# A change to a kernel

A Trainium2 kernel in raw Bass. Each change is traced through the code before it is run; then its result is given, and at the end why.

## The inputs

From the reference program:

~~~python
D_MODEL = 1024
BATCH = 1
SEQ = 256
DEPTH = 2
GRID_W = 64
CTX_LEN = 256
N_MIXERS = 4
Q_BLOCK = 128
ROPE_BASE = 10000.0
EPS = 1e-6
ADA_CHUNKS = 6
RET_HEADS = 4
RET_DK = D_MODEL // RET_HEADS
RET_DV = 2 * RET_DK
RET_CHUNK = 128
DIFF_HEADS = 8
DIFF_DH = D_MODEL // (2 * DIFF_HEADS)
DIFF_DV = 2 * DIFF_DH
NA_HEADS = 16
NA_DH = D_MODEL // NA_HEADS
NA_WIN_H = 8
NA_WIN_W = 16
MLA_HEADS = 16
MLA_Q_RANK = 256
MLA_KV_RANK = 128
MLA_NOPE = 64
MLA_ROPE = 32
MLA_V = 64
MLA_QK = MLA_NOPE + MLA_ROPE
FFN_HIDDEN = -(-8 * D_MODEL // (3 * 256)) * 256
N_MIXERS_2 = 2
D_FF = 4 * D_MODEL
CONV_WIDTH = 31
CONV_DIM = D_MODEL
MLSTM_INNER = 2 * D_MODEL
MLSTM_HEADS = 4
MLSTM_HEAD_DIM = MLSTM_INNER // MLSTM_HEADS
QKV_CONV_WIDTH = 5
CHUNK = 128
N_A = (DEPTH + 1) // 2
N_B = DEPTH // 2
ALPHA = (2 * DEPTH) ** 0.25
BETA = (8 * DEPTH) ** -0.25
LN_EPS = 1e-5
_drawn_inputs = setup_inputs
def setup_inputs(seed=0):
    out = dict(first_inputs(seed))
    for name, value in second_inputs(seed + 1).items():
        if name != "x":
            out[name + "_2"] = value
    return out
def setup_inputs(seed=0):
    import zlib
    import numpy as np
    out = dict(_drawn_inputs(seed))
    spreads = {}
    factors = {'ret_norm_g': 8.0,
     'diff_q_norm_g': 8.0,
     'diff_k_norm_g': 8.0,
     'diff_lambda': 8.0,
     'diff_subln_g': 24.052,
     'ada_b_2': 2.995,
     'conv_b_pw1_2': 8.0,
     'conv_b_dw_2': 8.0,
     'conv_ln_g_2': 35.719,
     'conv_ln_b_2': 41.824,
     'conv_b_pw2_2': 22.635,
     'ml_b_conv_2': 8.0,
     'ml_b_o_2': 26.115,
     'ml_gn_g_2': 28.546,
     'ml_skip_2': 28.586}
    for name, (base, spread) in spreads.items():
        noise = np.random.default_rng([zlib.crc32(name.encode()), seed]).standard_normal(out[name].shape)
        drawn = base * np.exp(spread * noise) if base else spread * noise
        out[name] = __import__('jax').numpy.asarray(drawn.astype(out[name].dtype))
    for name, factor in factors.items():
        out[name] = (out[name] * factor).astype(out[name].dtype)
    return out
~~~

## The kernel

This version passes the check below. Parts that the changes do not touch are left out, as marked.

~~~python
import math
from contextlib import ExitStack
import numpy as np
import concourse.bass as bass
from concourse import mybir
P = 128
D = 1024
LAT = 256
CTX = 256
TOK = LAT + CTX
DC = D // P
GRID_W = 64
# ... lines 13 to 37 left out
PHASES = [("ret_qk", 16), ("ret_v", 16), ("ret_g", 16), ("ret_out", 16), ("ffn0_in", 44), ("ffn0_out", 22),
          ("diff_q", 8), ("diff_k", 8), ("diff_v", 8), ("diff_out", 8), ("ffn1_in", 44), ("ffn1_out", 22),
          ("pw1", 16), ("pw2", 8),
# ... lines 41 to 43 left out
FIRST = {}
_n = 0
for _name, _count in PHASES:
    FIRST[_name] = _n
# ... lines 48 to 52 left out
BANK_PHASES = [("ret_v", 4, 4), ("ret_out", 1, 8), ("ffn0_out", 1, 8), ("diff_out", 1, 8),
               ("ffn1_out", 1, 8), ("pw2", 1, 8), ("mlp0a_out", 1, 8), ("mlp0b_out", 1, 8), ("ml_v", 4, 4),
# ... lines 55 to 67 left out
SLOTS = 4
# ... lines 69 to 152 left out
def program(nc, weights, ada, c_rows_d, x_t, ctx2_t, vecs_d, consts_d, ret_rope_d, ret_decay_d, diff_tab_d, lam_d,
# ... lines 154 to 159 left out
    MUL, ADD, SUB, MAX, MIN = ALU.mult, ALU.add, ALU.subtract, ALU.max, ALU.min
    ctx = ExitStack()
    with ctx:
# ... lines 163 to 166 left out
        RAW = at("w_raw", [P, SLOTS, 1024], 0)
        WHI = at("w_hi", [P, SLOTS, 1024], 16 * K, F32R)
        WLO = at("w_lo", [P, SLOTS, 1024], 32 * K, F32R)
# ... lines 170 to 239 left out
                eng.wait_ge(S("tile_done"), FIRST[ph] + tile0 + DC // per)
# ... lines 241 to 324 left out
        def S(name):
            held = SHARED[name][0] if name in SHARED else name
            if held not in sems:
                sems[held] = ctx.enter_context(nc.semaphore(held))
            return sems[held]
# ... lines 330 to 373 left out
                eng.wait_ge(S("tile_done"), FIRST[ph] + COUNT[ph] // groups * (group + 1))
# ... lines 375 to 389 left out
        def _(sp):
# ... lines 391 to 396 left out
            for n in range(ADA_FIRST):
                if n == 4:
                    for s in range(LOOKAHEAD):
                        sp.dma_start(RAW[:, s, :], weights[s]).then_inc(raw_full[s], 16)
                sp.dma_start(ADA_RAW[:, n, :], ada[n]).then_inc(S(f"ada_first{n // 2}"), 16)
            sp.dma_start(RAW[:, LOOKAHEAD, :], weights[LOOKAHEAD]).then_inc(raw_full[LOOKAHEAD], 16)
# ... lines 403 to 416 left out
            def load_early_ada(ph, n_ada, g0, area, ahead=None):
                n0 = FIRST[ph] + SLOTS + LOOKAHEAD
                for t in range(COUNT[ph]):
# ... lines 420 to 422 left out
                    sp.wait_ge(S("w_lo_done"), t + (n0 + 1 - SLOTS))
                    sp.dma_start(RAW[:, slot, :], weights[t + n0]).then_inc(raw_full[slot], 16)
# ... lines 425 to 428 left out
            def conv_shifts(p, blocks=range(4)):
                slot = p % CONV_RING
                sp.wait_ge(S("pw1_a_free"), p + 1)
                if p >= CONV_RING:
                    sp.wait_ge(S("conv_pe_done"), p - CONV_RING + 1)
                for i in blocks:
                    sp.dma_start(CSHIFT[:, slot, i, :], conv_shifted_rows(p, i)).then_inc(S(f"conv_shifted{slot}"), 16)
            def load_phase(ph, n_ada=0, g0=0, area=None, goes_on=False, at_tile=0):
                n0 = FIRST[ph] + SLOTS + LOOKAHEAD + at_tile
                total = COUNT[ph] - at_tile - (SLOTS + LOOKAHEAD if ph == PHASES[-1][0] else 0)
                if ph == "ffn0_in" and not at_tile:
                    total = n_ada
                paired = n_ada if goes_on or not n_ada else n_ada - 4
                def step(t, s, with_ada):
                    slot = (n0 + s) % SLOTS
                    sp.wait_ge(S("w_lo_done"), t + (n0 + 1 - SLOTS))
                    sp.dma_start(RAW[:, slot, :], weights[t + n0]).then_inc(raw_full[slot], 16)
                    if with_ada:
                        sp.wait_ge(S("ada_used"), t + (g0 + 1))
                        load_ada(t + (g0 + 2), s % 2, area)
                tiles(sp, paired, 4, lambda t, i, s: step(t, s, True))
                for t in range(paired, n_ada):
                    step(t, t, t < n_ada - 2)
                tiles(sp, total - n_ada, 4, lambda t, i, s: step(t + n_ada, s + n_ada, False))
            for slot in range(2):
                load_ada(slot, slot, AREA_A)
            for n in range(SLOTS, SLOTS + LOOKAHEAD):
                sp.wait_ge(S("w_lo_done"), n + 1 - SLOTS)
                sp.dma_start(RAW[:, n % SLOTS, :], weights[n]).then_inc(raw_full[n % SLOTS], 16)
            load_phase("ret_qk", 16, 0, AREA_A, goes_on=True)
            sp.wait_ge(S("silu_c_done"), 2)
            sp.dma_start(c_spill, C_ROWS[:, :, :]).then_inc(S("stored"), 16)
            load_phase("ret_v", 16, 16, AREA_A)
            load_phase("ret_g")
            sp.wait_ge(S("stored"), 16)
            sp.wait_ge(S("ret_y_done"), 16)
            rows_and_ada(32, 1, AREA_B)
            def next_rows():
                sp.wait_ge(S("ret_y_lo_done"), 16)
                load_rows(1, AREA_G)
            load_early_ada("ret_out", 16, 32, AREA_B, next_rows)
            sp.wait_ge(S("x_upd"), DC)
            sp.dma_start(x_spill, X[:, :, :]).then_inc(S("stored"), 16)
            sp.wait_ge(S("stored"), 32)
            sp.wait_ge(S("ada_used"), 48)
            for slot in range(2):
                sp.wait_ge(S("raw_done"), DC + 4 + 2 * slot)
                load_ada(48 + slot, slot, AREA_G)
            load_phase("ffn0_in", 32, 48, AREA_G)
            rows_and_ada(80, 3, AREA_G)
            load_phase("ffn0_in", 12, 80, AREA_G, at_tile=32)
            sp.wait_ge(S("tile_done"), FIRST["ffn0_out"])
            rows_and_ada(92, 3, AREA_B)
            sp.dma_start(X[:, :, :], x_spill).then_inc(S("x_back"), 16)
            load_early_ada("ffn0_out", 22, 92, AREA_B)
            load_phase("diff_q")
            load_phase("diff_k")
            load_phase("diff_v")
            load_phase("diff_out")
            load_phase("ffn1_in")
            rows_and_ada(114, 3, AREA_E)
            load_phase("ffn1_out", 6, 114, AREA_E)
            first = FIRST["pw1"] + SLOTS + LOOKAHEAD
# ... lines 492 to 500 stand in the diff
            load_phase("mlp0a_out", 16, 136, AREA_F, goes_on=True)
            load_phase("mlp0b_in", 16, 152, AREA_F, goes_on=True)
            load_phase("mlp0b_out", 8, 168, AREA_F)
            for ph, _ in PHASES[PHASES.index(("up", 64)):]:
                load_phase(ph)
            for t in range(2):
                for half in range(2):
                    sp.wait_ge(S("tok_out"), N("tok_out", 2 * t + half + 1))
                    sp.dma_start(out_d[:, t, half, :], ZTOK[:, t, half, :]).then_inc(S("stored"), 16)
            sp.wait_ge(S("stored"), 32 + 4 * 16)
        @block.gpsimd
        def _(pool):
            pool.wait_ge(S("h_lo_done"), 4)
            pool.dma_start(ROPE[:, :, :, :], ret_rope_d).then_inc(S("rope_in"), 16)
            for t in range(16):
                if t == 4:
                    pool.dma_start(TMP[:, 0:1024], ret_decay_d[:, 0:2, :].rearrange("p a n -> p (a n)")).then_inc(S("decay_in"), 16)
                    pool.dma_start(TMP[:, 1024:2048], ret_decay_d[:, 4:6, :].rearrange("p a n -> p (a n)"))\
                        .then_inc(S("decay_in"), 16)
                pool.wait_ge(S("qk_lat"), t + 1)
                pool.tensor_tensor(QK[:, t, 0:LAT], QK[:, t, 0:LAT], tmp(4)[:, t % 2 * LAT:(t % 2 + 1) * LAT], ADD)\
                    .then_inc(S("qk_rope_done"), 1)
            pool.wait_ge(S("tile_done"), FIRST["ffn0_out"] + COUNT["ffn0_out"])
            pool.dma_start(DTAB[:, :], diff_tab_d).then_inc(S("diff_tab_in"), 16)
            pool.dma_start(DLAM[:, :], lam_d).then_inc(S("diff_tab_in"), 16)
            own = Chain(pool, S("pool_own"))
            pool.wait_ge(S("dtok_tab"), 2)
            for g in range(3):
                for i in range(4):
                    pool.wait_ge(S("dtok_row"), 4 * g + i + 1)
                    if g and i == 0:
                        pool.wait_ge(S("dtok_turn"), 4 * g)
                    if g == 0:
                        table = DGTAB[:, 0, i // 2, 0:64]
                    elif i < 2:
                        table = DGTAB[:, 1, i, 0:64]
                    else:
                        table = DTAB[:, 384:448]
                    pool.tensor_tensor(by_map(DXC[:, i, :]), by_map(DXR[:, i, :]),
                                       table.unsqueeze(1).broadcast_to([P, 8, DIFF_DH]), MUL).then_inc(S("dtok_cos"), 1)
            pool.wait_ge(S("h_lo_done"), 3 * DC)
            pool.dma_start(X[:, :, LAT:TOK], ctx2_t).then_inc(S("x_in"), 16)
            pool.dma_start(CTAB[:, :], conv_tab_d).then_inc(S("conv_tab_in"), 16)
            for a in range(2 * DIFF_HEADS):
                pool.wait_ge(S("d_inverse"), N("d_inverse", a + 1))
                pool.tensor_scalar(D_MIX[:, a:a + 1], D_S0[:, a:a + 1], D_R1[:, a:a + 1], DCOL[:, 0:1], MUL, MUL)\
# ... lines 547 to 557 stand in the diff
                    def tile(t, i, s, done=done):
                        pool.wait_ge(S("m_sq_done"), t + (done + 1))
                        pool.wait_ge(S("m_hi_done"), t + (done + 1))
                        pool.tensor_tensor(mlo[:, t, 0:T], tmp(s % 2, T), mhi[:, t, 0:T].bitcast(F32), SUB)\
                            .then_inc(S("mlp_free"), 1)
                    tiles(pool, COUNT[ph], 8, tile)
            relu_lo(0, TOK)
            pool.wait_ge(S("h_lo_done"), 7 * DC)
            pool.dma_start(X[:, 0:3, LAT:TOK], w_gate_d).then_inc(S("ml_tables_in"), 16)
            pool.wait_ge(S("z_free"), MLC)
            pool.dma_start(z_spill, MZ[:, :, :]).then_inc(S("z_spilled"), 16)
            for g in range(4):
                pool.wait_ge(S("vt_tr"), 4 * g + 1)
                if g:
                    pool.wait_ge(S("v_spilled"), 16 * g)
                part = slice(512 * g, 512 * (g + 1))
                pool.dma_start(v_spill[:, :, part], MV[:, :, part]).then_inc(S("v_spilled"), 16)
            pool.wait_ge(S("v_spilled"), 64)
            pool.wait_ge(S("gate_mm"), 16)
            pool.dma_start(BO[:, :], b_o_d).then_inc(S("ml_tables_in"), 16)
            for g in range(4):
                pool.wait_ge(S("o_done"), 4 * (g + 1))
                pool.dma_start(o_spill[:, :, 1024 * g:1024 * (g + 1)], MOG[:, g % 2, :, :])\
                    .then_inc(S(f"o_spilled{g % 2}"), 16)
            pool.wait_ge(S("xcl_done"), N("xcl_done", 1))
            pool.dma_start(xc_spill, XC[:, :, 0:LAT]).then_inc(S("xcl_spilled"), 16)
            pool.wait_ge(S("xcl_spilled"), N("xcl_spilled", 16))
            pool.dma_start(ROWS[0:36, R_SEL, :], sel_d).then_inc(S("sel_in"), 16)
            pool.wait_ge(S("rows_done"), 1)
            pool.dma_start(tmp(4)[:, 256:512], consts_d[2:4].rearrange("a p n -> p a n")).then_inc(S("tri_in"), 16)
            pool.wait_ge(S("tile_done"), FIRST["ml_q"] + COUNT["ml_q"])
            pool.wait_ge(S("v_spilled"), 64)
            pool.dma_start(MV2[:, :, :], v_spill).then_inc(S("v_back"), 16)
            pool.wait_ge(S("rb_copy"), 8)
            for g in range(2):
                pool.wait_ge(S(f"o_spilled{g}"), 32)
            pool.wait_ge(S("ml_cols_copy"), 1)
            for h in range(ML_HEADS):
                if h == 1:
                    pool.wait_ge(S("head_done"), 2)
                elif h == 3:
                    pool.wait_ge(S("head_done"), 4)
                pool.dma_start(MO2(h)[:, :, :, :], o_by_head[:, :, :, h, :])\
                    .then_inc(S("o_third_back" if h == 2 else "o_back"), 16)
            pool.dma_start(XCL[:, :, :], xc_spill).then_inc(S("xcl_back"), 16)
            pool.wait_ge(S("ml_scores_done"), ML_HEADS)
            pool.dma_start(MZ2[:, :, :], z_spill).then_inc(S("z_back"), 16)
            for c in range(MLC):
                pool.wait_ge(S("ml_y_hi"), c + 1)
                pool.tensor_tensor(MYLO[:, c, :], tmp(c % 4, LAT), MYHI[:, c, :].bitcast(F32), SUB)\
                    .then_inc(S("ml_y_lo"), 1)
            pool.wait_ge(S("ml_y_raw"), MLC)
            pool.dma_start(LNROWS[:, :, :], ln_rows_d).then_inc(S("ln_rows_in"), 16)
            relu_lo(1, LAT)
        @block.tensor
        def _(pe):
# ... lines 614 to 618 left out
            def w(slot, a, n):
                return WHI[:, slot, a:a + n], WLO[:, slot, a:a + n]
# ... lines 621 to 631 left out
            def turn_over(n, bank):
                for _ in range(n):
                    mm(PS[bank][:, 0:256], ONES[:, :], VECS[:, 0:256], start=True, stop=True)
            def half_rows(g0, banks, m, j, between):
                for s in range(LOOKAHEAD):
                    pe.wait_ge(S("w_lo_done"), g0 + s + 1)
# ... lines 638 to 649 left out
                            last.then_inc(S("tile_done"), 1)
            def half_cols(ph, hi, lo, ready, ready_base, bank_left, j, tail, steps, opening=0):
                g0, n = FIRST[ph], COUNT[ph]
                for st, cols in STREAMS:
                    for k in range(opening):
                        pe.wait_ge(S("w_lo_done"), g0 + k + 1)
# ... lines 656 to 660 left out
                            last.then_inc(S("tile_done"), 1)
                ready_base = ready_base + opening
                for k in range(opening, n - tail):
                    slot = (g0 + k) % SLOTS
                    pe.wait_ge(S("w_lo_done"), g0 + k + 1)
# ... lines 666 to 673 left out
                    last.then_inc(S("tile_done"), 1)
                pe.wait_ge(S("w_lo_done"), g0 + n)
# ... lines 676 to 691 left out
                        last.then_inc(S("tile_done"), tail)
# ... lines 693 to 731 left out
            def gemm_rows(ph, T, m, free, body=8, granted=0, upd0=None, half=None, ahead=LOOKAHEAD,
# ... lines 733 to 736 left out
                def tile(t, i, s):
                    slot, bank = (g0 + s) % SLOTS, s % 8
                    pe.wait_ge(S("w_lo_done"), t + (g0 + 1))
# ... lines 740 to 744 left out
                    last.then_inc(S("tile_done"), 1)
                for s in range(ahead):
                    if half is None and not lows_by_chunk:
                        pe.wait_ge(S("w_lo_done"), g0 + s + 1)
# ... lines 749 to 758 left out
                            last.then_inc(S("tile_done"), 1)
# ... lines 760 to 772 left out
            def gemm_cols(ph, T, hi, lo, ready, ready_base, bank_left=None):
                g0, n = FIRST[ph], COUNT[ph]
                for k in range(n):
                    slot = (g0 + k) % SLOTS
                    pe.wait_ge(S("w_lo_done"), g0 + k + 1)
# ... lines 778 to 785 left out
                    last.then_inc(S("tile_done"), 1)
            def gemm_tokens(ph, group, n_k, hi, lo, n_t, bank0, first_wait, between):
                g0 = FIRST[ph] + group * n_k
                for k in range(n_k):
                    slot = (g0 + k) % SLOTS
                    pe.wait_ge(S("w_lo_done"), g0 + k + 1)
# ... lines 792 to 800 left out
                    last.then_inc(S("tile_done"), 1)
# ... lines 802 to 823 left out
            turn_over(4, 3)
# ... lines 825 to 839 left out
            turn_over(1, 3)
            first_columns(0)
            turn_over(5, 3)
# ... lines 843 to 851 left out
            for g in range(4):
                for k in range(DC):
                    tile = FIRST["ret_v"] + 4 * g + k // 2
                    if k % 2 == 0:
                        pe.wait_ge(S("w_lo_done"), tile + 1)
# ... lines 857 to 867 left out
                        last.then_inc(S("tile_done"), 1)
# ... lines 869 to 905 left out
            turn_over(2, 3)
# ... lines 907 to 923 left out
            turn_over(2, 2)
# ... lines 925 to 929 left out
            def d_products(g, chunk, between):
                ph, tile0, per = D_TILES[g]
                for k in range(DC):
                    tile = FIRST[ph] + tile0 + k // per
                    if k % per == 0:
                        pe.wait_ge(S("w_lo_done"), tile + 1)
# ... lines 936 to 945 left out
                        last.then_inc(S("tile_done"), 1)
# ... lines 947 to 990 left out
            turn_over(3, 2)
# ... lines 992 to 1032 left out
            def do_out(k, banks):
                slot = (FIRST["diff_out"] + k) % SLOTS
                pe.wait_ge(S("w_lo_done"), FIRST["diff_out"] + k + 1)
# ... lines 1036 to 1042 left out
                    last.then_inc(S("tile_done"), 1)
# ... lines 1044 to 1063 left out
            turn_over(7, 1)
# ... lines 1065 to 1069 left out
            gemm_cols("ffn1_out", LAT, FHI1, FLO1, "f_lo_done", FFN_C)
            def pw1_bank(t):
                return 3 * (t // 2 % 2) + t % 2
            def conv_bank(p):
                return 3 * (p % 2) + 2
            def pw1_tile(t):
                pe.wait_ge(S("w_lo_done"), FIRST["pw1"] + t + 1)
                if t >= 4:
                    pe.wait_ge(S("pw1_a_free" if t % 2 else "pw1_gate_free"), t // 2 - 1)
                for k in range(DC):
                    last = split_mm(PS[pw1_bank(t)][:, :], w((FIRST["pw1"] + t) % SLOTS, k * P, P),
                                    (HHI[:, k, :], HLO[:, k, :]), k == 0, k == DC - 1)
                last.then_inc(S("tile_done"), 1)
            def conv_taps(p):
                if p >= 2:
                    pe.wait_ge(S("conv_z_done"), p - 1)
                if p in (0, DC - 1):
                    turn_over(6 if p == 0 else 4, conv_bank(p))
                pe.wait_ge(S("conv_sets_done"), N("conv_sets_done", p + 1))
                shifted = f"conv_shifted{p % CONV_RING}"
                pe.wait_ge(S(shifted), N(shifted, 64 * (p // CONV_RING + 1)))
                for n in range(PE_SETS[p]):
                    for i in range(4):
                        out = PS[conv_bank(p)][32 * i:32 * i + 32, :].rearrange("p (r w) -> p r w", w=GRID_W)
                        last = mm(out, CSETS[:, 4 * p + n, i, :], conv_rows(CSHIFT[:, :, i, :], p, CONV_SHIFTS * n),
                                  start=n == 0, stop=n == PE_SETS[p] - 1)
                last.then_inc(S("conv_pe_done"), 1)
            def conv_feature_sum(c):
                pe.wait_ge(S("conv_z_done"), c + 1)
                last = mm(PS[6][:, :], ONES[:, :], CZ[:, c, :], start=c == 0, stop=c == DC - 1)
                if c == DC - 1:
                    last.then_inc(S("ln_sum_done"), 1)
            def opening_part(s, k, cols):
                return split_mm(PS[pw1_bank(s)][:, cols], w((FIRST["pw1"] + s) % SLOTS, k * P, P),
                                (HHI[:, k, cols], HLO[:, k, cols]), k == 0, k == DC - 1)
            for s in range(2):
                pe.wait_ge(S("w_lo_done"), FIRST["pw1"] + s + 1)
                pe.wait_ge(S("x_upd"), 24 + s + 1)
                for k in range(DC):
                    opening_part(s, k, C_COLS)
            for k in range(DC):
                pe.wait_ge(S("h_lo_done"), 4 * DC + k + 1)
                for s in range(2):
                    last = opening_part(s, k, L_COLS)
                    if k == DC - 1:
                        last.then_inc(S("tile_done"), 1)
            for t in range(2, 16):
                pw1_tile(t)
                if t % 2 and t < 13:
                    conv_taps(t // 2 - 1)
                elif t >= 6 and t % 2 == 0:
                    conv_feature_sum(t // 2 - 3)
            conv_taps(DC - 3)
            conv_taps(DC - 2)
# ... lines 1124 to 1130 stand in the diff
                pe.wait_ge(S("sq_done"), sq_at(4) + i + 1)
                mm(PS[CZ_BANKS[i // DC]][:, L_COLS], ONES[:, :], cz_square(i), start=i % DC == 0, stop=i % DC == DC - 1)\
                    .then_inc(S("sq_used"), 1)
            turn_over(6, 0)
            pe.wait_ge(S("std_done"), std_at(4) + 2)
            half_cols("pw2", HHI, HLO, "cz_lo_done", 0, None, 2, 2, lambda i: ln_steps(i, 2, 32), opening=OPENING)
            def tok_block(ph, hi, lo, half, s, t, stop):
                n_half = COUNT[ph] // 2
                slot = (FIRST[ph] + n_half * half + s) % SLOTS
                tok = slice(t * P, (t + 1) * P)
                for kk in range(2):
                    k = 2 * s + kk
                    last = split_mm(PS[2 * t + half][:, :], (hi[:, k, tok], lo[:, k, tok]),
                                    w(slot, 512 * kk, 512), k == 0, stop and kk == 1)
                return last
            def out_tokens(relu0, free0):
                g0, n_half = FIRST["mlp1_out"], MLP_HALF_C
                def block(half, s, t):
                    return tok_block("mlp1_out", MHI1, MLO1, half, s, t, s == n_half - 1)
                for half in range(2):
                    tail = 0 if half == 0 else LOOKAHEAD
                    for s in range(n_half - tail):
                        pe.wait_ge(S("w_lo_done"), g0 + n_half * half + s + 1)
                        if half == 0:
                            pe.wait_ge(S("mlp_free"), free0 + 2 * s + 2)
                        for t in range(2):
                            if s == 0:
                                pe.wait_ge(S("m_relu_done"), relu0 + 2 * t + half + 1)
                            last = block(half, s, t)
                        last.then_inc(S("tile_done"), 1)
                for s in range(n_half - LOOKAHEAD, n_half):
                    pe.wait_ge(S("w_lo_done"), g0 + n_half + s + 1)
                    last = block(1, s, 0)
                last.then_inc(S("y_tok"), 1)
                for s in range(n_half - LOOKAHEAD, n_half):
                    last = block(1, s, 1)
                last.then_inc(S("y_tok"), 1)
            def turn_normed():
                for t in range(2):
                    turn_over(2 + 2 * t, 0)
                    pe.wait_ge(S("zn_dve"), N("zn_dve", t + 1))
                    pe.wait_ge(S("zn_act"), N("zn_act", t + 1))
                    for c in range(DC):
                        last = nc.tensor.transpose(PS[4 + 2 * t + c // 4][:, c % 4 * P:(c % 4 + 1) * P],
                                                   ZD[:, t, c // 4, c % 4 * P:(c % 4 + 1) * P], IDENT[:, :])
                        if c % 4 == 3:
                            last.then_inc(S("zn_turned"), 1)
            def mlp(j, T, q, m, xbase):
                if j:
                    turn_normed()
                    turn_over(3, 0)
                mhi, mlo = (MHI, MLO) if j == 0 else (MHI1, MLO1)
                for n, (ph_in, ph_out, done) in enumerate(MLP_PARTS[j]):
                    before = done + 8 * (2 * j + n)
# ... lines 1185 to 1207 left out
            for n in range(LOOKAHEAD, COUNT["up"]):
# ... lines 1209 to 1212 left out
                if kind == "g":
# ... lines 1214 to 1216 left out
                    pe.wait_ge(S("w_lo_done"), g0 + n + 2)
# ... lines 1218 to 1221 left out
                            last.then_inc(S("tile_done"), 1)
                else:
                    pe.wait_ge(S("w_lo_done"), g0 + n + 1)
# ... lines 1225 to 1229 left out
                last.then_inc(S("tile_done"), 1)
            def quarter(ph, g, ready, free, between):
                of_keys = ph == "ml_k"
                for k in range(MLC):
                    tile = FIRST[ph] + 8 * g + k // 2
                    if k % 2 == 0:
                        pe.wait_ge(S("w_lo_done"), tile + 1)
# ... lines 1237 to 1250 left out
                        last.then_inc(S("tile_done"), 1)
# ... lines 1252 to 1366 left out
            for o in range(MLC):
# ... lines 1368 to 1373 left out
                for half in range(2):
                    n = 2 * o + half
                    tile = FIRST["ml_q"] + n
                    pe.wait_ge(S("w_lo_done"), tile + 1)
# ... lines 1378 to 1382 left out
                    last.then_inc(S("tile_done"), 1)
# ... lines 1384 to 1446 left out
            for s in range(n_half):
                for f in range(4 + 2 * s, min(6 + 2 * s, MLC)):
                    turn_h(f)
                pe.wait_ge(S("w_lo_done"), g0 + s + 1)
# ... lines 1451 to 1455 left out
                last.then_inc(S("tile_done"), 1)
# ... lines 1457 to 1463 left out
            for s in range(n_half - 2):
                pe.wait_ge(S("w_lo_done"), g0 + n_half + s + 1)
                for t in range(2):
                    last = down_block(1, s, t)
                last.then_inc(S("tile_done"), 1)
            for s in range(n_half - 2, n_half):
                pe.wait_ge(S("w_lo_done"), g0 + n_half + s + 1)
# ... lines 1471 to 1473 left out
                down_block(1, s, 1).then_inc(S("tile_done"), 1)
            mlp(1, LAT, 7, 7, 32 + 8 + 16)
        @block.scalar
        def _(act):
# ... lines 1478 to 1480 left out
            def hi(n, slot, first=False):
                act.wait_ge(raw_full[slot], raw_full_value(n, slot))
                if not first:
                    act.wait_ge(S("tile_done"), n - LOOKAHEAD)
                f(WHI[:, slot, :], RAW[:, slot, :], ACT.Copy).then_inc(S("w_hi_done"), 1)
# ... lines 1486 to 1488 left out
            def whole_ahead(ph, t):
# ... lines 1490 to 1492 left out
                act.wait_ge(S("tile_done"), n - LOOKAHEAD)
                f(WFULL[:, slot, 0:512], RAW[:, slot, 0:512], ACT.Copy).then_inc(S("w_hi_done"), 1)
# ... lines 1495 to 1635 left out
                act.wait_ge(S("tile_done"), t + (FIRST["ret_g"] + 1))
# ... lines 1637 to 1640 left out
            act.wait_ge(S("tile_done"), 15 + (FIRST["ret_g"] + 1))
# ... lines 1642 to 1721 left out
                        act.wait_ge(S("tile_done"), t + (FIRST[ph] + 1))
# ... lines 1723 to 1838 left out
            for t in range(16):
                p = t // 2
                hi_ahead("pw1", t, t)
                if t % 2 == 0:
                    act.wait_ge(S("tile_done"), FIRST["pw1"] + t + 1)
                    if p >= 2:
                        act.wait_ge(S("pw1_a_free"), p - 1)
                    f(tmp(3 + p % 2), PS[3 * (p % 2)][:, :], ACT.Sigmoid, bias=vec("b_pw1", 8 + p))\
                        .then_inc(S("pw1_gate_free"), 1)
# ... lines 1848 to 1871 left out
            hi_ahead("pw2", 0, 0)
# ... lines 1873 to 1885 left out
            for t in range(1, COUNT["pw2"] - 1):
                hi_ahead("pw2", t, t)
            def mlp(j, T, q, m, ln):
                if j == 0:
                    ln_halves("pw2", q, m, 2, ln, fused_shift)
# ... lines 1891 to 1902 left out
                        act.wait_ge(S("tile_done"), t + (FIRST[ph] + 1))
# ... lines 1904 to 1932 left out
                    act.wait_ge(S("tile_done"), FIRST["up"] + n + 1)
                    f(XMHI[:, t, :], PS[t % 4][:, :], ACT.Copy).then_inc(S("up_hi_done"), 1)
                elif kind == "z":
                    act.wait_ge(S("tile_done"), FIRST["up"] + n + 1)
# ... lines 1937 to 1956 left out
            act.wait_ge(S("tile_done"), FIRST["ml_v"])
# ... lines 1958 to 1972 left out
                act.wait_ge(S("tile_done"), FIRST["ml_o"] + 48 + k + 1)
# ... lines 1974 to 1999 left out
                act.wait_ge(S("tile_done"), FIRST["ml_k"] + 24 + n + 1)
# ... lines 2001 to 2110 left out
        def _(dve):
            V = nc.vector
            own = Chain(dve, S("dve_own"))
            def lo(n, slot):
                dve.wait_ge(S("w_hi_done"), n + 1)
                V.tensor_tensor(WLO[:, slot, :], RAW[:, slot, :], WHI[:, slot, :].bitcast(F32), SUB)\
                    .then_inc(S("w_lo_done"), 1)
            def lo_ahead(ph, t, s):
                n0 = FIRST[ph] + LOOKAHEAD
                lo(t + n0, (n0 + s) % SLOTS)
            def whole_ahead(ph, t):
                n = t + FIRST[ph] + LOOKAHEAD
                slot = n % SLOTS
                dve.wait_ge(S("w_hi_done"), n + 1)
                V.tensor_copy(WFULL[:, slot, 512:1024], RAW[:, slot, 512:1024]).then_inc(S("w_lo_done"), 1)
# ... lines 2126 to 2173 left out
            def modulate(m, T, scale, shift, normed=True, weight_low=None):
                for c in range(DC + 1):
# ... lines 2176 to 2186 left out
                    if g >= 0:
                        dve.wait_ge(S("h_hi_done"), m * DC + g + 1)
                        for st, cols in streams(T):
                            low = HLO[:, g, cols] if T == TOK else HHI[:, g, C_COLS]
                            last = V.scalar_tensor_tensor(low, hbuf(g)[:, cols], shift(g, st),
                                                          HHI[:, g, cols].bitcast(F32), ADD, SUB)
# ... lines 2193 to 2211 left out
                        dve.wait_ge(S("tile_done"), FIRST[ph] + COUNT[ph] - tail)
# ... lines 2213 to 2227 left out
                    dve.wait_ge(S("tile_done"), FIRST[ph] + COUNT[ph])
# ... lines 2229 to 2240 left out
            def lat_lo(c, j, shift):
                dve.wait_ge(S("lat_hi"), N("lat_hi", DC * j + c + 1))
                V.scalar_tensor_tensor(HLO[:, c, L_COLS], hbuf(c)[:, L_COLS], shift(c, 0),
                                       HHI[:, c, L_COLS].bitcast(F32), ADD, SUB).then_inc(S("lat_lo"), 1)
            def ctx_modulate(m, scale, shift, low=None):
                for c in range(DC + 1):
# ... lines 2247 to 2252 left out
                    if g >= 0:
                        dve.wait_ge(S("h_hi_done"), m * DC + g + 1)
                        V.scalar_tensor_tensor(HLO[:, g, C_COLS], hbuf(g)[:, C_COLS], shift(g, 1),
                                               HHI[:, g, C_COLS].bitcast(F32), ADD, SUB).then_inc(S("h_lo_done"), 1)
# ... lines 2257 to 2282 left out
            def ln_halves(ph, q, m, j, ln, layer, gate, scale, shift):
# ... lines 2284 to 2293 left out
                for c in range(DC):
                    V.tensor_tensor(X[:, c, L_COLS], X[:, c, L_COLS], tmp(2)[:, L_COLS], SUB).then_inc(S("lat_centered"), 1)
# ... lines 2296 to 2310 left out
                for c in range(DC):
                    V.tensor_tensor(X[:, c, C_COLS], X[:, c, C_COLS], tmp(2)[:, C_COLS], SUB).then_inc(S("z_centered"), 1)
# ... lines 2313 to 2320 left out
            def log_sigmoid(q, x, a, e, u, l, t1, out, weights=None):
# ... lines 2322 to 2328 left out
                own(V.tensor_tensor(e, e, t1, SUB))
# ... lines 2330 to 2340 left out
                own(V.tensor_tensor(out, a, e, SUB))
# ... lines 2342 to 2378 left out
            def first_low(k):
                cols = slice(k * P, (k + 1) * P)
                if k == 0:
                    dve.wait_ge(S("w_hi_done"), LOOKAHEAD)
                last = V.tensor_tensor(WLO[:, 0:LOOKAHEAD, cols], RAW[:, 0:LOOKAHEAD, cols],
                                       WHI[:, 0:LOOKAHEAD, cols].bitcast(F32), SUB)
                if k == DC - 1:
                    last.then_inc(S("w_lo_done"), LOOKAHEAD)
            for g in range(ADA_GROUPS):
# ... lines 2388 to 2394 left out
                for c in (2 * g, 2 * g + 1):
# ... lines 2396 to 2398 left out
                    V.tensor_tensor(HLO[:, c, :], hbuf(c), HHI[:, c, :].bitcast(F32), SUB).then_inc(S("h_lo_done"), 1)
            dve.wait_ge(S("silu_c_done"), 2)
            dve.wait_ge(S("rope_in"), 16)
            dve.wait_ge(S("w_lo_done"), LOOKAHEAD)
# ... lines 2403 to 2407 left out
                dve.wait_ge(S("tile_done"), FIRST["ret_qk"] + t + 1)
# ... lines 2409 to 2472 left out
            def ret_lo(c):
                dve.wait_ge(S("ret_y_hi_done"), c + 1)
                V.tensor_tensor(YLO[:, c, :], RG[:, c, :], YHI[:, c, :].bitcast(F32), SUB)\
# ... lines 2476 to 2516 left out
            def ffn(layer, T, q, m, x0):
# ... lines 2518 to 2524 left out
                def tile(t, i, s, t0=0):
                    p = i * 4 + (s // 2 + t0 // 2)
                    raw, gate = tmp(s // 2 % 2, T), tmp(3 + s // 2 % 2, T)
                    if layer == 1:
                        dve.wait_ge(S("tile_done"), t + (FIRST[ph] + 1))
# ... lines 2530 to 2540 left out
                        V.tensor_tensor(flo[:, p, 0:T], raw, fhi[:, p, 0:T].bitcast(F32), SUB)\
# ... lines 2542 to 2545 left out
                    if s % 2:
                        dve.wait_ge(S("tile_done"), t + (FIRST[ph] + t0 + 1))
# ... lines 2548 to 2550 left out
                        V.tensor_tensor(flo[:, p, 0:T], raw, fhi[:, p, 0:T].bitcast(F32), SUB)\
# ... lines 2552 to 2562 left out
                else:
# ... lines 2564 to 2567 left out
                    for t in range(FFN_C):
# ... lines 2569 to 2581 left out
                        if 1 <= c <= DC:
                            dve.wait_ge(S("c4_hi"), N("c4_hi", c))
                            V.scalar_tensor_tensor(HLO[:, c - 1, C_COLS], hbuf(c - 1)[:, C_COLS], shift(c - 1, 1),
                                                   HHI[:, c - 1, C_COLS].bitcast(F32), ADD, SUB)
                    def lat_low(c):
                        dve.wait_ge(S("h_hi_done"), 4 * DC + c + 1)
                        V.scalar_tensor_tensor(HLO[:, c, L_COLS], hbuf(c)[:, L_COLS], shift(c, 0),
                                               HHI[:, c, L_COLS].bitcast(F32), ADD, SUB).then_inc(S("h_lo_done"), 1)
# ... lines 2590 to 2663 left out
            own(V.tensor_tensor(DCOL[:, 0:1], DCOL[:, 3:4], DCOL[:, 2:3], SUB))
# ... lines 2665 to 2689 left out
            def d_head_rstd(i, cols):
                dve.wait_ge(S("d_std"), N("d_std", i + 1))
                own(V.reciprocal(D_RSTD[:, cols], D_VAR[:, cols]))
            for n in range(23, 26):
                d_low(n)
            for u in range(2):
                for m in range(2):
                    d_maximum(u, m)
            d_inverse(0)
            d_probs(0)
            d_low(26)
            v_copies(4)
            for u in range(2, 17):
                if u < 16:
                    d_maximum(u, 0)
                d_inverse(u - 1)
                if u < 16:
                    d_maximum(u, 1)
                d_probs(u - 1)
                if u == 16:
                    V.scalar_tensor_tensor(D_EPS, D_S0, EPS, D_S0, MUL, MUL)
                if u >= 6 and u % 2 == 0:
                    d_head_sum((u - 6) // 2)
            d_head_var(6, slice(0, 12))
            d_head_rstd(0, slice(0, 12))
            def do_scale(h):
                for n in (2 * h, 2 * h + 1):
                    last = V.tensor_scalar(DO[:, n, :], DO[:, n, :], D_RSTD[:, n:n + 1], None, MUL)
                last.then_inc(S("d_scaled"), 1)
            def do_lo(i):
                bank, heads = DO_TURNS[i]
                n = len(heads)
                part = slice(heads[0], heads[0] + n)
                dve.wait_ge(S("do_hi_done"), i + 1)
                V.scalar_tensor_tensor(DOLO[:, part, :].rearrange("p h n -> p (h n)"), PS[bank][:, 0:n * LAT],
                                       DCOL[:, 1:2], DOHI[:, part, :].rearrange("p h n -> p (h n)").bitcast(F32),
                                       MUL, SUB).then_inc(S("do_lo_done"), n)
            for h in range(4):
                do_scale(h)
            d_head_sum(6)
            do_lo(0)
            d_head_sum(7)
            d_head_var(8, slice(12, 16))
            do_lo(1)
            for h in range(4, 6):
                do_scale(h)
            d_head_rstd(1, slice(12, 16))
            for h in range(6, 8):
                do_scale(h)
            for i in range(2, 5):
                do_lo(i)
            weights_only("diff_out", less=1)
            residual("diff_out", LAT, 1, 2, 16)
            last_weight("diff_out")
# ... lines 2744 to 2749 stand in the diff
                edge = GRID_W - CONV_PAD
                V.scalar_tensor_tensor(rows[:, :, CONV_PAD:CONV_PAD + GRID_W], a, vec("b_pw1", p), g, ADD, MUL)
                V.scalar_tensor_tensor(rows[:, CONV_ROWS:CONV_ALL - 1, CONV_PAD + GRID_W:CONV_PITCH],
                                       a[:, CONV_ROWS + 1:CONV_ALL, 0:CONV_PAD], vec("b_pw1", p),
                                       g[:, CONV_ROWS + 1:CONV_ALL, 0:CONV_PAD], ADD, MUL)
                V.scalar_tensor_tensor(rows[:, CONV_ROWS + 1:CONV_ALL, 0:CONV_PAD],
                                       a[:, CONV_ROWS:CONV_ALL - 1, edge:GRID_W], vec("b_pw1", p),
                                       g[:, CONV_ROWS:CONV_ALL - 1, edge:GRID_W], ADD, MUL)\
                    .then_inc(S("pw1_a_free"), 1)
                dve.wait_ge(S("pw1_a_free"), p + 1)
            lo_ahead("pw1", 0, 0)
            lo_ahead("pw1", 1, 1)
            dve.wait_ge(S("conv_tab_in"), N("conv_tab_in", 16))
            def conv_sets(p):
                n = 4 * PE_SETS[p]
                V.tensor_tensor(CSETS[:, 4 * p:4 * p + PE_SETS[p], :, :].rearrange("p n i c -> p (n i) c"),
                                CTAB[:, 0:32].unsqueeze(1).broadcast_to([P, n, 32]),
                                CTAB[:, 32 + 32 * p:32 + 32 * p + n].unsqueeze(2).broadcast_to([P, n, 32]), MUL)\
                    .then_inc(S("conv_sets_done"), 1)
            def conv_z(p):
                dve.wait_ge(S("conv_pe_done"), p + 1)
                V.tensor_tensor(CZ[:, p, :], CACC[:, 2 * (p % 2), :], PS[3 * (p % 2) + 2][:, :], ADD)\
                    .then_inc(S("conv_z_done"), 1)
# ... lines 2773 to 2781 stand in the diff
                    lo_ahead("pw1", t, t)
                first = CONV_SHIFTS * PE_SETS[p] + ACT_TAPS
                for n, j in enumerate(range(first, CONV_W)):
                    acc = (acc0, acc1)[n % 2].rearrange("p (r w) -> p r w", w=GRID_W)
                    x_j, w_j = conv_rows(CIN, p, j), vec("w_dw", p * CONV_W + j)
                    if n < ACT_TAPS:
                        dve.wait_ge(S("conv_first"), N("conv_first", ACT_TAPS * p + n + 1))
                    ins = V.scalar_tensor_tensor(acc, x_j, w_j, acc, MUL, ADD)
                    own.at += 1
# ... lines 2791 to 2796 stand in the diff
                own(V.tensor_tensor(acc0, acc0, acc1, ADD))
                if p < DC - 1:
                    conv_sets(p + 1)
# ... lines 2800 to 2805 stand in the diff
                own(V.tensor_scalar(tmp(2)[:, cols], PS[6][:, cols], 1.0 / D, None, MUL))
                for c in range(DC):
                    V.tensor_tensor(CZ[:, c, cols], CZ[:, c, cols], tmp(2)[:, cols], SUB).then_inc(S("z_centered"), 1)
            dve.wait_ge(S("z_centered"), 2 * DC)
            def cz_inverse(st):
                dve.wait_ge(S("std_done"), std_at(4) + st + 1)
                inverse_row(STREAMS[st][1])
# ... lines 2813 to 2818 stand in the diff
                    V.tensor_tensor(CZ[:, c, cols], CZ[:, c, cols], tmp(2)[:, cols], MUL).then_inc(S("cz_norm"), 1)
                if s >= 2:
                    c, cols = CZ_STEPS[s - 2]
                    dve.wait_ge(S("cz_hi_done"), s - 1)
                    V.tensor_tensor(HLO[:, c, cols], tmp(s % 2)[:, cols], HHI[:, c, cols].bitcast(F32), SUB)\
                        .then_inc(S("cz_lo_done"), 1)
                if s == 8:
                    lo_ahead("pw2", 0, 0)
            def norm_gains(g, b, j, layer, first, used=(0, 1)):
                a = layer * 2 * ADA_TILES
                sc, sh = (MOD[:, a + 2 * DC * k:a + 2 * DC * (k + 1)] for k in (first + 1, first))
                gain, bias = vec(g, 8 * j, DC), vec(b, 8 * j, DC)
                f_gain, f_bias = FUSE[:, 0:2 * DC], FUSE[:, 2 * DC:4 * DC]
                a_gain, a_bias = FUSE[:, 4 * DC:5 * DC], FUSE[:, 5 * DC:6 * DC]
                for st in used:
                    V.tensor_tensor(f_gain[:, st::2], sc[:, st::2], gain, MUL)
                    V.tensor_tensor(f_bias[:, st::2], sc[:, st::2], bias, MUL)
                V.tensor_scalar(a_gain, gain, ALPHA, None, MUL)
                own(V.tensor_scalar(a_bias, bias, ALPHA, None, MUL))
                for st in used:
                    own(V.tensor_tensor(f_bias[:, st::2], f_bias[:, st::2], sh[:, st::2], ADD))
            lo_ahead("pw2", 1, 1)
            for c in range(DC):
                if c == 4:
                    lo_ahead("pw2", 2, 2)
                for st, cols in STREAMS:
                    g = mod(2, 2, c, st)
                    own(V.tensor_tensor(FUSE[:, 0:1], vec("b_pw2", c), g, MUL))
                    last = V.tensor_scalar(X[:, c, cols], X[:, c, cols], ALPHA, FUSE[:, 0:1], MUL, ADD)
                    own(last)
            norm_gains("ln1_g", "ln1_b", 0, 2, 3)
            for t in range(3, COUNT["pw2"] - 2):
                lo_ahead("pw2", t, t)
            def tok_sum(z, g, t, half, rest):
                z = z[:, t, half, :]
                own(V.tensor_tensor(halves(z), halves(PS[2 * t + half][:, :]), gate_row(g, half), MUL))
                own(V.tensor_tensor(z, z, rest, ADD))
            def tok_stats(z, t, half):
                own(V.bn_stats(ZSTAT[:, t, 6 * half:6 * half + 6], z[:, t, half, :]))
            def turned(t, half):
                return PS[4 + 2 * t + half][:, :]
            def tok_var(t):
                V.bn_aggr(ZCOL[:, t, 0:2], ZSTAT[:, t, :]).then_inc(S("tok_var"), 1)
            def tok_centered(t, half):
                z = ZTOK[:, t, half, :]
                V.scalar_tensor_tensor(z, z, ZCOL[:, t, 0:1], LNROWS[:, 2, 512 * half:512 * half + 512], SUB, MUL)
            def tok_out(t, half):
                z = ZTOK[:, t, half, :]
                V.scalar_tensor_tensor(z, z, ZCOL[:, t, 3:4], LNROWS[:, 3, 512 * half:512 * half + 512], MUL, ADD)\
                    .then_inc(S("tok_out"), 1)
            def tok_rstd(t):
                dve.wait_ge(S("tok_std"), N("tok_std", t + 1))
                own(V.reciprocal(ZCOL[:, t, 3:4], ZCOL[:, t, 2:3]))
            def tok_norm():
                for t in range(2):
# ... lines 2874 to 2898 left out
            def down_features():
# ... lines 2900 to 2903 left out
                def low(g):
                    part = slice(2 * g, 2 * g + 2)
                    dve.wait_ge(S("f1_hi"), N("f1_hi", g + 1))
                    V.tensor_tensor(HHI[:, part, LAT + P:TOK], FRAW[1][:, part, :], HHI[:, part, P:LAT].bitcast(F32), SUB)\
                        .then_inc(S("h_lo_done"), 2)
                for b in range(2):
# ... lines 2910 to 2914 left out
                    V.tensor_tensor(HHI[:, part, LAT:LAT + P], FRAW[0][:, part, :], HHI[:, part, 0:P].bitcast(F32), SUB)
# ... lines 2916 to 2942 left out
            def mlp(j, T, q, m, ln, x0):
# ... lines 2944 to 2947 left out
                else:
                    norm_modulate(ln, q, m, T, ("pw2", 2, 2))
# ... lines 2950 to 2954 left out
                            dve.wait_ge(S("tile_done"), t + (FIRST[ph] + 1))
# ... lines 2956 to 2996 left out
                                dve.wait_ge(S("tile_done"), FIRST[ph_out] + MLP_HALF_C)
# ... lines 2998 to 3008 left out
            for n in range(COUNT["up"]):
# ... lines 3010 to 3014 left out
                if kind == "x":
                    dve.wait_ge(S("up_hi_done"), t + 1)
                    V.tensor_tensor(XMLO[:, t, :], PS[t % 4][:, :], XMHI[:, t, :].bitcast(F32), SUB)\
# ... lines 3018 to 3020 left out
            dve.wait_ge(S("tile_done"), FIRST["up"] + COUNT["up"])
# ... lines 3022 to 3051 left out
            def x_lo(k):
                dve.wait_ge(S("xc_hi_done"), k + 1)
                V.tensor_tensor(XMLO[:, k, :], XC[:, k, :], XMHI[:, k, :].bitcast(F32), SUB).then_inc(S("xc_lo_done"), 1)
# ... lines 3055 to 3127 left out
                dve.wait_ge(S("tile_done"), FIRST["ml_q"] + 2 * o + 2)
# ... lines 3129 to 3147 left out
            own(V.tensor_tensor(R(R_DIFF), R(R_IN), R(R_SUM), SUB))
# ... lines 3149 to 3283 left out
                    dve.wait_ge(S("tile_done"), FIRST["down"] + MLC // 2)
# ... lines 3285 to 3292 left out
            dve.wait_ge(S("tile_done"), FIRST["down"] + COUNT["down"])
# ... lines 3294 to 3340 left out
def kernel(**inputs):
# ... lines 3342 to 3354 left out
    ret, diff, pw1 = a["ret_w_in"][0], a["diff_w_in"][0], a["conv_w_pw1_2"][0]
    up, w_q = a["ml_w_up_2"][0], a["ml_w_q_2"][0]
    parts = [_rows(ret[:, :2048]), _col_halves(ret[:, 2048:4096]), _rows(ret[:, 4096:]), _cols(a["ret_w_out"][0]),
             *ffn(0), _cols(diff[:, :1024]), _col_halves(diff[:, 1024:2048]), _col_halves(diff[:, 2048:]), _cols(a["diff_w_out"][0]), *ffn(1),
             _pairs(_rows(pw1[:, D:]), _rows(pw1[:, :D])), _cols(a["conv_w_pw2_2"][0]), *mlp(0),
# ... lines 3360 to 3433 left out
~~~

## The check

Each version is built for the chip and then run in the instruction-level simulator with its race detector on. The run must end, and the outputs must be finite and agree with the reference within bounds. A version can fail by a data race, a semaphore race, a deadlock, NaN or inf, wrong values, a read of memory that it has not written, or a refusal by the build. The simulator fills memory that was never written with NaN and refuses most reads of bytes that still belong to an earlier tile.

## Change 1, to the kernel above

~~~diff
--- before.py
+++ after.py
@@ -492,9 +492,10 @@
             for t in range(COUNT["pw1"]):
                 if t % 2 == 0 and t:
                     conv_shifts(t // 2 - 1)
+                if t == 14:
+                    conv_shifts(DC - 1, range(2))
                 sp.wait_ge(S("w_lo_done"), first + t + 1 - SLOTS)
                 sp.dma_start(RAW[:, (first + t) % SLOTS, :], weights[first + t]).then_inc(raw_full[(first + t) % SLOTS], 16)
-            conv_shifts(DC - 1, range(2))
             load_phase("pw2")
             rows_and_ada(120, 3, AREA_F)
             load_phase("mlp0a_in", 16, 120, AREA_F, goes_on=True)
@@ -547,11 +548,6 @@
                     .then_inc(S("d_mix"), 1)
             pool.wait_ge(S("tile_done"), FIRST["ffn1_out"] + CTX2_AT + DC + 2)
             own(pool.memset(CIN[:, :, :], 0.0))
-            for n in (FIRST["pw2"] + 1, FIRST["pw2"] + 2):
-                pool.wait_ge(S("w_lo_done"), n)
-                pool.wait_ge(S("w_hi_done"), n + 1)
-                pool.tensor_tensor(WLO[:, n % SLOTS, :], RAW[:, n % SLOTS, :], WHI[:, n % SLOTS, :].bitcast(F32), SUB)\
-                    .then_inc(S("w_lo_done"), 1)
             def relu_lo(j, T):
                 mlo, mhi = (MLO, MHI) if j == 0 else (MLO1, MHI1)
                 for ph, _, done in MLP_PARTS[j]:
@@ -1124,7 +1120,6 @@
             conv_feature_sum(DC - 3)
             conv_taps(DC - 1)
             conv_feature_sum(DC - 2)
-            turn_over(3, 0)
             conv_feature_sum(DC - 1)
             turn_over(3, 0)
             for i in range(2 * DC):
@@ -2744,6 +2739,8 @@
             ffn(1, LAT, 3, 3, 24)
             dve.wait_ge(S("pool_own"), CONV_ZERO)
             def conv_input(p):
+                dve.wait_ge(S("tile_done"), FIRST["pw1"] + 2 * p + 2)
+                dve.wait_ge(S("pw1_gate_free"), p + 1)
                 ps, gate = PS[3 * (p % 2) + 1], tmp(3 + p % 2)
                 rows = CIN[:, p % CONV_RING, 0:CONV_IN].rearrange("p (r w) -> p r w", w=CONV_PITCH)
                 a, g = (x[:, :].rearrange("p (r w) -> p r w", w=GRID_W) for x in (ps, gate))
@@ -2773,9 +2770,8 @@
             conv_sets(0)
             for p in range(DC):
                 t = 2 * p + 1
-                dve.wait_ge(S("tile_done"), FIRST["pw1"] + t + 1)
-                dve.wait_ge(S("pw1_gate_free"), p + 1)
-                conv_input(p)
+                if p < DC - 1:
+                    conv_input(p)
                 acc0, acc1 = CACC[:, 2 * (p % 2), :], CACC[:, 2 * (p % 2) + 1, :]
                 if 0 < p < DC - 1:
                     lo_ahead("pw1", t - 1, t - 1)
@@ -2791,6 +2787,8 @@
                     ins.then_inc(S("dve_own"), 1)
                     if n:
                         dve.wait_ge(S("dve_own"), own.at - 1)
+                if p == DC - 2:
+                    conv_input(DC - 1)
                 if p == DC - 1:
                     conv_z(p - 1)
                 dve.wait_ge(S("dve_own"), own.at)
@@ -2800,6 +2798,7 @@
                 if 0 < p < DC - 1:
                     conv_z(p - 1)
             conv_z(DC - 1)
+            lo_ahead("pw1", 14, 14)
             dve.wait_ge(S("conv_z_done"), 8)
             dve.wait_ge(S("ln_sum_done"), 1)
             for _, cols in STREAMS:
@@ -2813,6 +2812,7 @@
             cz_inverse(0)
             for s in range(len(CZ_STEPS) + 2):
                 if s == OPENING:
+                    lo_ahead("pw1", 15, 15)
                     cz_inverse(1)
                 if s < len(CZ_STEPS):
                     c, cols = CZ_STEPS[s]
~~~

### Trace

**1. The hunks in order.**
- SP: `conv_shifts(DC - 1, range(2))` moves from after the pw1 load loop to t == 14. It touches CSHIFT, CIN and `conv_shifted`.
- Pool: the two low-part subtractions for pw2+1 and pw2+2 go (WLO, `w_lo_done`).
- PE: one `turn_over(3, 0)` goes (bank 0).
- DVE: `conv_input` takes in its two waits.
- DVE: the loop head skips `conv_input` for p = 7.
- DVE: `conv_input(7)` is issued after the taps of p = 6.
- DVE: `lo_ahead("pw1", 14, 14)` follows `conv_z(7)`, and `lo_ahead("pw1", 15, 15)` runs at `s == OPENING`.

**2. Which weights do the two new lows cover?** LOOKAHEAD is not printed. The removed pool code handled n = pw2+1 and pw2+2. DVE covers offsets 0, 1 and then t-1, t for p = 1..6, which is 0..13. The later call `lo_ahead("pw2", 0, 0)` must follow. For 14 to land on pw2+1 = pw1+17, LOOKAHEAD is 3. Offset 13 is pw1+16 = pw2+0, 14 is pw2+1, 15 is pw2+2, and `pw2, 0` is pw2+3. No weight is missed or doubled, provided OPENING is at most 8. `half_cols` holds OPENING unfinished tiles in four slots, so it is small. At s = 8 the new call also stands ahead of the old one.

**3. Slots of those lows.** Weight pw1+17 takes the slot of pw1+13. ACT's `hi` waits `tile_done` n-3 = pw1+14, so tile 13 has been multiplied. DVE's `lo` waits `w_hi_done` n+1. RAW for weight 17 is loaded at SP t = 10 after `w_lo_done` pw1+14. Weight 18 is the same, one further on. All `w_lo_done` increments here now come from one engine in order, so the count still names a weight.

**4. Does SP now block something DVE needs?** SP t = 14 waits `w_lo_done` 7+14+1-4 = pw1+18, which is weight 17, issued by DVE only after `conv_z(7)`. `conv_z(7)` needs `conv_pe_done` 8, hence `conv_taps(7)`, hence its shifts. With the shifts after the loop this would be a cycle. The moved call stands before that wait at t = 14, after `conv_shifts(6)`. SP t = 13 waits pw1+17, given by `lo_ahead` 13 at p = 6. The cycle is broken.

**5. Can `conv_shifts(7)` itself proceed?** It waits `pw1_a_free` 8, from `conv_input(7)` on DVE at p = 6, and `conv_pe_done` 8-CONV_RING. PE runs tiles 14 and 15, then taps 5 and 6, and neither tap set needs the shifts of 7. Taps 6 need `conv_shifts(6)`, issued just before, and `conv_z_done` 5. The remaining blocks of 7 are issued in lines left out.

**6. Can `conv_input(7)` proceed at p = 6?** It waits `tile_done` pw1+16. `pw1_tile(15)` needs `w_lo_done` pw1+16, weight 15, from `lo_ahead` 12 at the head of p = 6, and `pw1_a_free` 6, given at p = 5. `pw1_tile(14)` needs gate 6. Between them `conv_feature_sum(4)` needs `conv_z_done` 5, given by `conv_z(4)` at the end of p = 5. PE skips taps at t = 13 (`t < 13`), so taps 5 do not stand in the way. `pw1_gate_free` 8 comes from ACT at t = 14, after weight 17 (loaded at SP t = 10), `tile_done` pw1+15 and `pw1_a_free` 6. All are available. ACT's conv part between t = 13 and 14 is left out.

**7. Operands of the early `conv_input(7)`.** It reads bank 4 and `tmp(4)`. Bank 4 was written by tile 15. PE's next writes are taps 5 in bank 5, then taps 6 in bank 2. ACT's sigmoid read bank 3. No bank is shared at that time. The accumulators CACC are not touched, and `own.at` is not altered by `conv_input`, so the following wait still covers the taps.

**8. Is the CIN slot free?** The write goes to `CIN[:, 7 % CONV_RING]`. Its earlier readers are DVE taps, ACT taps and the shift DMAs. DVE waited for its own taps and for `conv_first`. The DMAs are known complete through `conv_z`: it waits `conv_pe_done`, and PE waited `conv_shifted`. Before the change `conv_input(7)` followed `conv_z(5)`, issued at the end of p = 6. Now it precedes `conv_z(5)`, and the last one passed is `conv_z(4)`.
- With a ring of 3, slot 1 last held p = 4, whose DMAs `conv_z(4)` covers.
- With a ring of 2, slot 1 last held p = 5, and the SP reads issued at t = 12 would have no order against the new write, since tile 15 precedes taps 5 on PE.

The value of CONV_RING is in a line left out. The code writes literal `p % 2` for CACC, gate tiles and banks but a named ring here, which leans towards a different depth without proving it.

**9. `conv_shifted` counts.** The wait value for p = 7 is `N(shifted, 64*(7//RING + 1))`. Reuse of a slot's semaphore is gated by `conv_pe_done` 8-RING, which follows PE's wait on the previous use. Increments of two uses cannot mix, whichever depth holds.

**10. PE opening of pw2.** `half_cols` waits `w_lo_done` pw2+k+1. Weights pw2+1 and pw2+2 come at `conv_z(7)` and at `s == OPENING`. DVE up to that step waits on `ln_sum_done` and `std_done`. PE finishes the sums and squares before `half_cols`. ACT's hi parts for offsets 14 and 15 sit in its earlier loop. No ring of waits forms.

**11. Removed pieces.** The dropped `turn_over` only filled bank 0 with unread products. One `turn_over(3, 0)` still follows `conv_feature_sum(7)`, and the first square matmul has `start=True`. The pool's removed waits guarded only its two subtractions. `relu_lo` has its own waits on `m_sq_done` and `m_hi_done`.

**12. Weighing.** No deadlock, miscount or illegal operand follows from the printed lines. The riskiest access is the early write of `CIN[:, 7 % CONV_RING]`. It is closed by `conv_z(4)`'s wait on `conv_pe_done` 5 if the ring is at least 3, and is a data race on slot 1 if it is 2. The rest fits together, including the needed move of the shifts, so a pass is forecast with that reserve.

Verdict before the run: it passes the check (chance of passing: 64 in 100).

### Result

The version passed the check. It also gave the right result on a Trainium2 chip.

## Why change 1 passed

A near version deadlocked:

~~~text
DeadlockException: Deadlock detected!
simulate(): machine quiescent with 46 timeline(s) still parked — deadlock:
  core 0 I-1158: parked on SemWait { wait: SyncWait { sync_type: semaphore, id: 119, ant_name: Some("w_lo_done"), wait_mode: sem_ge_imm, wait_value: Some(246), wait_reg: None }, receive_overhead_ns: 0 }
  core 0 I-18084: parked on SemWait { wait: SyncWait { sync_type: semaphore, id: 245, ant_name: Some("z_centered"), wait_mode: sem_ge_imm, wait_value: Some(1), wait_reg: None }, receive_overhead_ns: 8 }
[cut]
~~~

From that version to this one:

~~~diff
--- before.py
+++ after.py
@@ -493,7 +493,8 @@
                 if t % 2 == 0 and t:
                     conv_shifts(t // 2 - 1)
+                if t == 14:
+                    conv_shifts(DC - 1, range(2))
                 sp.wait_ge(S("w_lo_done"), first + t + 1 - SLOTS)
                 sp.dma_start(RAW[:, (first + t) % SLOTS, :], weights[first + t]).then_inc(raw_full[(first + t) % SLOTS], 16)
-            conv_shifts(DC - 1, range(2))
             load_phase("pw2")
             rows_and_ada(120, 3, AREA_F)
~~~

The most fragile place is the load wait on `w_lo_done` in SP's pw1 loop. Pool no longer computes the low parts of pw2+1 and pw2+2, and DVE issues `lo_ahead("pw1", 14, 14)` only after `conv_z(DC - 1)`. FIRST["pw1"] is 228 and LOOKAHEAD is 3, so the wait at t is 232 + t. At t = 14 it is 246, exactly the value in the near version's message.

With `conv_shifts(DC - 1, range(2))` after the loop, the cycle is as follows. SP waits for the low of weight 245. DVE owes it but is held in `conv_z(7)` on `conv_pe_done` 8. PE's `conv_taps(7)` waits on the shifted rows. Their copies stand behind SP's wait. The second parked entry, `z_centered` 1, is likely a later consumer of DVE's centering, which also lies past `conv_z(7)`. The other entries are cut.

`if t == 14:` with the shifts under it puts the copies ahead of the wait. Their own wait on `pw1_a_free` 8 is met by `conv_input(DC - 1)`, issued at p = 6 without needing anything from 246 on. The rule comes from the code: SP meets its waits in program order. The message confirms the stuck value.

The trace in hindsight. The forecast was right. Step 4 decided it: it recounted the wait at t = 14 as pw1+18, which is 246, and described the very cycle that the near version hit. Steps 5 and 6 showed that the moved shifts can proceed. Step 2 inferred LOOKAHEAD as 3, which the message's 246 confirms. Step 8 rested on CONV_RING in a left-out line. The clean run with the race detector settles that doubt for this version: the early `CIN` write is ordered, likely with a ring deeper than 2. Step 5 left the other two blocks of shift 7 to unseen lines, and steps 6 and 10 rested partly on left-out ACT lines; the completed run shows no cycle there.

To carry over. When low-part work is moved behind a step that needs a DMA, compute the semaphore value at each later wait on the DMA's issuing queue, and check that the DMA is issued before the first wait that only the moved work can meet.
